# A change to a kernel

A Trainium2 kernel in Tile. Each change is traced through the code before it is run; then its result is given, and at the end why.

## The inputs

From the reference program:

~~~python
D_MODEL = 1024
BATCH = 1
SEQ = 1024
DEPTH = 2
N_MIXERS = 2
CONV_EXPAND = 2
CONV_WIDTH = D_MODEL * CONV_EXPAND
CONV_K = 3
HEAD_DIM = 64
HEADS_PER_GROUP = D_MODEL // HEAD_DIM
DILATED_GROUPS = ((128, 1), (512, 4), (2048, 16))
N_GROUPS = len(DILATED_GROUPS)
ATTN_WIDTH = HEADS_PER_GROUP * HEAD_DIM
QKV_COLS = N_GROUPS * 3 * ATTN_WIDTH
BLOCK = 128
N_BUCKETS = 32
MAX_DISTANCE = 2048
EPS = 1e-6
N_CONV_LAYERS = (DEPTH + 1) // 2
N_ATTN_LAYERS = DEPTH // 2
kernel_name = "hybrid_shortconv_dilated_attn_trunk"
_drawn_inputs = setup_inputs
def setup_inputs(seed: int = 0) -> dict:
    key = jax.random.key(seed)
    ks = jax.random.split(key, 12)
    f32 = jnp.float32
    nc, na = N_CONV_LAYERS, N_ATTN_LAYERS
    x = jax.random.normal(ks[0], (BATCH, SEQ, D_MODEL), f32)
    conv_norm = 1.0 + 0.1 * jax.random.normal(ks[1], (nc, D_MODEL), f32)
    conv_w_in = jax.random.normal(ks[2], (nc, D_MODEL, 4 * CONV_WIDTH), f32) * D_MODEL ** -0.5
    conv_w = jax.random.normal(ks[3], (nc, CONV_K, CONV_WIDTH), f32) * CONV_K ** -0.5
    conv_w_out = jax.random.normal(ks[4], (nc, CONV_WIDTH, D_MODEL), f32) * CONV_WIDTH ** -0.5
    attn_norm = 1.0 + 0.1 * jax.random.normal(ks[5], (na, D_MODEL), f32)
    attn_w_in = jax.random.normal(ks[6], (na, D_MODEL, QKV_COLS + ATTN_WIDTH), f32) * D_MODEL ** -0.5
    attn_q_gain = 1.0 + 0.1 * jax.random.normal(ks[7], (na, N_GROUPS, HEAD_DIM), f32)
    attn_k_gain = 1.0 + 0.1 * jax.random.normal(ks[8], (na, N_GROUPS, HEAD_DIM), f32)
    attn_w_out = jax.random.normal(ks[9], (na, ATTN_WIDTH, D_MODEL), f32) * ATTN_WIDTH ** -0.5
    rel_bias = 0.5 * jax.random.normal(ks[10], (N_BUCKETS, N_GROUPS * HEADS_PER_GROUP), f32)
    return {"x": x, "conv_norm": conv_norm, "conv_w_in": conv_w_in, "conv_w": conv_w,
            "conv_w_out": conv_w_out, "attn_norm": attn_norm, "attn_w_in": attn_w_in,
            "attn_q_gain": attn_q_gain, "attn_k_gain": attn_k_gain, "attn_w_out": attn_w_out,
            "rel_bias": rel_bias}
def setup_inputs(seed=0):
    import zlib
    import numpy as np
    out = dict(_drawn_inputs(seed))
    spreads = {}
    factors = {'attn_norm': 4.017, 'attn_q_gain': 8.0, 'attn_k_gain': 8.0}
    for name, (base, spread) in spreads.items():
        noise = np.random.default_rng([zlib.crc32(name.encode()), seed]).standard_normal(out[name].shape)
        drawn = base * np.exp(spread * noise) if base else spread * noise
        out[name] = __import__('jax').numpy.asarray(drawn.astype(out[name].dtype))
    for name, factor in factors.items():
        out[name] = (out[name] * factor).astype(out[name].dtype)
    return out
~~~

## The kernel

This version passes the check below. Parts that the changes do not touch are left out, as marked.

~~~python
import math
from contextlib import ExitStack
import numpy as np
import concourse.bass as bass
import concourse.tile as tile
from concourse import mybir
from concourse._compat import with_exitstack
F32 = mybir.dt.float32
F32R = mybir.dt.float32r
I32 = mybir.dt.int32
AF = mybir.ActivationFunctionType
OP = mybir.AluOpType
AX = mybir.AxisListType
PSUM = bass.MemoryType.PSUM
DRAM = bass.MemoryType.DRAM
P = 128
D = 1024
S = 1024
KT = D // P
HALF = 512
PAD = 64
E = 2048
NE = E // P
H = 16
HP = H // 2
G = 3
# ... lines 27 to 29 left out
def trunk(ctx: ExitStack, tc: tile.TileContext, a, out):
    nc = tc.nc
    consts = ctx.enter_context(tc.tile_pool(name="consts", bufs=1))
    dram = ctx.enter_context(tc.tile_pool(name="dram", bufs=1, space=DRAM))
    even = ctx.enter_context(tc.tile_pool(name="even", bufs=1, side="right"))
    nc.gpsimd.memset(even.tile([P, 8], F32, name="even"), 0.0)
    later = []
    def const(name, shape):
        t = consts.tile(shape, F32, name=name)
        later.append((t, name))
# ... lines 40 to 43 left out
    def raw_row(src):
        raw = wp.tile([P, 1024], F32, name="wraw", tag="wraw", bufs=2)
# ... lines 46 to 59 left out
    ident = const("ident", [P, P])
    cw = const("conv_w", [P, NE, 3])
# ... lines 62 to 73 left out
    sqacc = consts.tile([P, S], F32, name="sqacc")
# ... lines 75 to 77 left out
    def stats(hf, pool, tmp):
        h4 = slice(4 * hf, 4 * hf + 4)
        ps = pool.tile([P, HALF], F32, name="st", tag="st")
# ... lines 81 to 83 left out
    def spread(hf, src, pool):
        cs = slice(hf * HALF, hf * HALF + HALF)
        pb = pool.tile([P, HALF], F32, name="st", tag="st")
        for j in range(4):
            b = hf * 4 + j
            nc.tensor.transpose(pb[:, j * P:(j + 1) * P], src[:, b:b + 1].to_broadcast([P, P]), ident)
# ... lines 90 to 97 left out
    x1d = dram.tile([KT, P, S], F32, name="x1d")
# ... lines 99 to 102 left out
    qkd = dram.tile([HP, G, 2, P, S], F32, name="qkd")
    vd = dram.tile([HP, G, P, S], F32, name="vd")
    zd = dram.tile([HP, P, S], F32, name="zd")
    nld = dram.tile([HP, 2, S * 4], F32, name="nld")
    fd = dram.tile([HP, G, 2, S], F32, name="fd")
    ydc = dram.tile([2, NE, P, HALF], F32, name="ydc")
    def half(hf):
        return slice(hf * HALF, hf * HALF + HALF)
    with tc.tile_pool(name="wq", bufs=1) as wq, tc.tile_pool(name="sle", bufs=1) as sle, \
            tc.tile_pool(name="sl", bufs=1) as sl, \
            tc.tile_pool(name="fp", bufs=1, side="right") as fp, \
            tc.tile_pool(name="pp", bufs=3, space=PSUM) as pp, tc.tile_pool(name="cps", bufs=4, space=PSUM) as cps, tc.tile_pool(name="cst", bufs=1, space=PSUM) as cst:
        R2 = sqacc
        B, X = {}, {}
# ... lines 117 to 119 left out
        def ftile():
            t = fp.tile([P, HALF], F32, name="f", tag="f", bufs=12)
            return t
        def gtile():
            t = cp.tile([P, HALF], F32, name="g", tag="g", bufs=3)
            return t
        def raw_w(src, parts=1):
            t = wq.tile([P, 1024], F32, name="wr", tag="wr", bufs=2)
            for c in range(parts):
                cs = slice(c * 1024 // parts, (c + 1) * 1024 // parts)
                nc.sync.dma_start(t[:, cs], src[:, cs])
            return t
        def split_w(src):
            t = wq.tile([P, 2, HALF], F32R, name="ws", tag="ws", bufs=8)
# ... lines 134 to 136 left out
        def load_x(hf):
            for kt in range(KT):
                xt = X[hf, kt] = ftile()
                if kt % 4 == 0:
                    B[kt // 4, hf] = block("abfg"[2 * hf + kt // 4])
# ... lines 142 to 144 left out
                hi, lo = (B[kt // 4, hf][:, kt % 4, i] for i in range(2))
                nc.scalar.activation(hi, xt, AF.Copy, scale=g1[:, kt:kt + 1])
                nc.vector.scalar_tensor_tensor(lo, xt, g1[:, kt:kt + 1], hi.bitcast(F32), op0=OP.mult,
                                               op1=OP.subtract)
                if hf == kt == 0:
                    W[0] = [split_w(r0[:, :HALF])]
                if hf == 0 and kt == 1:
                    W[0].append(split_w(r0[:, HALF:]))
                if hf == 1:
                    square(0, kt)
        def square(hf, kt):
            cs = slice(hf * HALF, hf * HALF + HALF)
# ... lines 157 to 162 left out
        def mixed(T):
# ... lines 164 to 167 left out
            def put(n, i, t):
                if i == 0:
                    T[n] = block(" dcef"[n])
                nc.scalar.activation(T[n][:, i, 0], t, AF.Copy)
                nc.vector.tensor_tensor(T[n][:, i, 1], t, T[n][:, i, 0].bitcast(F32), op=OP.subtract)
            fourth = []
            for i in range(4):
# ... lines 175 to 177 left out
                put(1, i, a12)
                nc.vector.scalar_tensor_tensor(a22, a22, g1[:, i + 4:i + 5], a12, op0=OP.mult, op1=OP.subtract)
                put(2, i, a22)
                nc.vector.scalar_tensor_tensor(a11, a11, ng1[:, i:i + 1], a22, op0=OP.mult, op1=OP.add)
                put(3, i, a11)
                nc.vector.scalar_tensor_tensor(a21, a21, g1[:, i + 4:i + 5], a22, op0=OP.mult, op1=OP.subtract)
                fourth.append(a21)
                yield
            for i in range(4):
                put(4, i, fourth[i])
            yield
        rts = {}
        def row_stats(hf):
            cs = slice(hf * HALF, hf * HALF + HALF)
            ps = cst.tile([P, HALF], F32, name="st", tag="st")
# ... lines 193 to 196 left out
        def row_spread(hf):
            cs = slice(hf * HALF, hf * HALF + HALF)
            rt = rts[hf]
            pb = cst.tile([P, HALF], F32, name="st", tag="st")
            for j in range(4):
                nc.tensor.transpose(pb[:, j * P:(j + 1) * P], rt[:, j:j + 1].to_broadcast([P, P]), ident)
            nc.scalar.activation(R[:, cs], pb, AF.Copy)
            nc.scalar.activation(R2[:, cs], R[:, cs], AF.Square)
        def tables(v):
# ... lines 206 to 210 left out
            def use():
                pv = cst.tile([P, HALF], F32, name="st", tag="st")
# ... lines 213 to 222 left out
        def prepare(s1_, s2_):
            w = {}
            r1, r2 = raw_w(s1_, 2), raw_w(s2_, 2)
            lo_, up_ = slice(0, HALF), slice(HALF, 1024)
            def mix(x, y, op):
                t = wq.tile([P, HALF], F32, name="sr", tag="sr", bufs=3)
# ... lines 229 to 234 left out
            s1 = mix(r2[:, lo_], r2[:, up_], OP.add)
            s2 = mix(s1, r1[:, lo_], OP.subtract)
# ... lines 237 to 240 left out
            s3 = mix(r1[:, lo_], r2[:, lo_], OP.subtract)
# ... lines 242 to 245 left out
            s4 = mix(r1[:, up_], s2, OP.subtract)
            w[3] = split_w(s4)
            yield w
        def product(ps, w, b, new, end):
            for k in range(4):
                ws = slice(k * P, k * P + P)
                nc.tensor.matmul(ps, w[:, 0, ws], b[:, k, 0], start=new and k == 0, stop=False,
                                 skip_group_check=not new)
                nc.tensor.matmul(ps, w[:, 0, ws], b[:, k, 1], start=False, stop=False, skip_group_check=not new)
                nc.tensor.matmul(ps, w[:, 1, ws], b[:, k, 0], start=False, stop=end and k == 3,
                                 skip_group_check=not new)
# ... lines 257 to 263 left out
        def strassen(sources, pair, between, made):
# ... lines 265 to 267 left out
            for n in range(len(sources)):
                now = pair(n, w[n])
                nxt = prepare(*sources[n + 1]) if n + 1 < len(sources) else iter(())
                for at, (name, who) in enumerate(((1, now), (2, now), (4, last), (6, now), (5, now), (3, last), (7, now))):
# ... lines 272 to 274 left out
                    got = next(nxt, None)
                    if got is not None and len(w) == n + 1:
                        w.append(got)
# ... lines 278 to 280 left out
        with tc.tile_pool(name="rp", bufs=1, side="right") as rp, tc.tile_pool(name="cp", bufs=2, side="right") as cp, \
                tc.manual_schedule(engines={mybir.EngineType.PE}):
            R = rp.tile([P, S], F32, name="R")
            rel = cp.tile([33, G * H], F32, name="rel", tag="rel", bufs=1)
            VB, US, TS, SZ = {}, {}, {}, {}
            def vb_of(e):
                if e not in VB:
                    VB[e] = cp.tile([P, 2 + S], F32, name="vb", tag="vb")
                    nc.gpsimd.memset(VB[e][:, 0:2], 0.0)
                return VB[e]
            def gate_z(e, hf, z):
                nc.scalar.activation(z, z, AF.Silu)
                nc.gpsimd.tensor_tensor(z, z, R[:, half(hf)], op=OP.mult)
                SZ[e, hf] = z
            def taps(e, hf):
                t = gtile()
                o, vb = hf * HALF, VB[e]
                nc.scalar.activation(t, vb[:, o:o + HALF], AF.Copy, scale=cw[:, e, 0:1])
                nc.vector.scalar_tensor_tensor(t, vb[:, o + 1:o + 1 + HALF], cw[:, e, 1:2], t, op0=OP.mult, op1=OP.add)
                nc.vector.scalar_tensor_tensor(t, vb[:, o + 2:o + 2 + HALF], cw[:, e, 2:3], t, op0=OP.mult, op1=OP.add)
                TS[e, hf] = t
            def close(e, hf, b):
                t = TS[e, hf]
                nc.vector.tensor_tensor(t, b, t, op=OP.mult)
                nc.gpsimd.tensor_tensor(t, t, SZ[e, hf], op=OP.mult)
                nc.gpsimd.dma_start(ydc[hf, e], t)
            W = {}
            def products(k, hf, pool=cps):
                ps = pool.tile([P, HALF], F32, name="pp", tag="pp")
                for kt in range(KT):
                    w, b = W[k][kt // 4], B[kt // 4, hf]
                    ws = slice(kt % 4 * P, kt % 4 * P + P)
# ... lines 313 to 316 left out
            def evac(e, k, hf, ps):
                cs = half(hf)
# ... lines 319 to 327 left out
                else:
                    taps(e, hf)
                    close(e, hf, ps)
            def plain_w(e, k, parts):
                r = raw_w(a["conv_w_in"][e, k], parts)
                W[k] = [split_w(r[:, :HALF]), split_w(r[:, HALF:])]
            with tc.manual_schedule(engines={mybir.EngineType.Activation}):
                ps, T = {}, {}
                mix = mixed(T)
# ... lines 337 to 343 left out
                ps[2, 0] = products(2, 0)
                ps[0, 1] = products(0, 1)
                row_stats(0)
                for kt in range(KT):
                    square(1, kt)
                plain_w(0, 3, 2)
                ps[1, 1] = products(1, 1, pp)
                ps[2, 1] = products(2, 1, pp)
                row_spread(0)
                row_stats(1)
                for k in range(3):
                    evac(0, k, 0, ps[k, 0])
                next(mix)
                ps[3, 0] = products(3, 0, pp)
                row_spread(1)
                for k in range(3):
# ... lines 360 to 372 stand in the diff
                def p1():
                    v["x"] = pp.tile([P, HALF], F32, name="pp", tag="pp")
                    product(v["x"], w[1], B[0, 0], True, True)
                    v["m1"] = copied(v["x"])
                def p2():
                    z = cps.tile([P, HALF], F32, name="pp", tag="pp")
                    product(z, w[2], B[1, 0], True, True)
                    c11 = added(z, v["m1"])
                    if pr == 0:
                        nc.gpsimd.tensor_tensor(c11, c11, R2[:, half(0)], op=OP.mult)
                        US[e, 0] = c11
                    else:
                        nc.gpsimd.tensor_tensor(c11, c11, R[:, half(0)], op=OP.mult)
                        gate_z(e, 0, c11)
                def p6():
                    product(v["x"], w[6], T[2], False, True)
# ... lines 389 to 395 left out
                def p4():
                    product(v["x"], w[4], T[4], False, True)
                    if pr == 0:
                        nc.vector.tensor_tensor(vb_of(e)[:, 2:2 + HALF], v["x"], US[e, 0], op=OP.mult)
                        taps(e, 0)
                    else:
                        close(e, 0, v["x"])
                def p3():
                    product(v["z"], w[3], B[1, 1], False, True)
                    c12 = added(v["z"], v["u2"])
                    if pr == 0:
                        nc.gpsimd.tensor_tensor(c12, c12, R2[:, half(1)], op=OP.mult)
                        nc.vector.tensor_tensor(vb_of(e)[:, 2 + HALF:2 + S], v["c22"], c12, op=OP.mult)
                        taps(e, 1)
                    else:
                        nc.gpsimd.tensor_tensor(c12, c12, R[:, half(1)], op=OP.mult)
# ... lines 412 to 415 left out
            def between(n, at):
                e, pr = pairs[n]
                if at or pr:
# ... lines 419 to 425 left out
            strassen([[a["conv_w_in"][e, 2 * pr + i] for i in range(2)] for e, pr in pairs], pair, between,
                     lambda: next(mix))
        with tc.tile_pool(name="ev", bufs=1, side="right", reuse_waits="tile") as ev, tc.tile_pool(name="xb", bufs=1, side="right", reuse_waits="tile") as xb, \
                tc.tile_pool(name="sm", bufs=2, side="right", reuse_waits="tile") as sm, \
# ... lines 430 to 433 left out
            Y, part = {}, {}
            def parts_of(dst, i, src, scale=None):
                hi, lo = dst[:, i, 0], dst[:, i, 1]
                if scale is None:
                    nc.scalar.activation(hi, src, AF.Copy)
                    nc.vector.tensor_tensor(lo, src, hi.bitcast(F32), op=OP.subtract)
                else:
                    nc.scalar.activation(hi, src, AF.Copy, scale=scale)
                    nc.vector.scalar_tensor_tensor(lo, src, scale, hi.bitcast(F32), op0=OP.mult, op1=OP.subtract)
# ... lines 443 to 451 left out
            def x1_tile(hf, kt):
                t = ftile()
                nc.sync.dma_start(t, x1d[kt, :, half(hf)])
                return t
            B, T, V1, V3 = {}, {}, {}, {}
            WO, ps = {}, {}
            def chunk(hf, dt, q):
# ... lines 459 to 461 left out
                for k in range(4):
                    ws = slice(k * P, k * P + P)
# ... lines 464 to 466 left out
            def row(hf, dt):
                cs = half(hf)
# ... lines 469 to 474 left out
                if hf == 0:
                    if i == 0:
                        B[dt // 4, 0] = block("ef"[dt // 4])
                    parts_of(B[dt // 4, 0], i, x1, g2[:, dt:dt + 1])
# ... lines 479 to 512 left out
            for hf in range(2):
# ... lines 514 to 518 left out
                for n, dt in enumerate(order):
# ... lines 520 to 536 left out
            pairs = []
            for m in range(12):
                pairs += [("qk",) + units[2 * m], ("qk",) + units[2 * m + 1]]
                pairs += [("z", 2 * (m // 3 - 1))] if m in (3, 6) else []
                pairs += [("v", 2 * m)]
            pairs += [("z", 4), ("z", 6)]
# ... lines 543 to 553 left out
            def out_tile(which):
                return spare()[:, 2 * S + which * S:3 * S + which * S]
            due = {}
            def pair(n, w):
                p = pairs[n]
                kind = p[0]
                v, u = {}, {}
                def got(col, hf, t, ps=None):
                    cs = half(hf)
                    if kind == "qk":
# ... lines 564 to 566 left out
                        if "st" not in u:
                            u["st"] = sm.tile([P, 2, 32], F32, name="st", tag="st")
                        sq = ftile()
                        nc.scalar.activation(sq, t, AF.Square)
                        nc.vector.tensor_reduce(out=u["st"][:, col, hf * 16:(hf + 1) * 16],
                                                in_=sq.rearrange("p (c q) -> p c q", q=32), op=OP.add, axis=AX.X,
                                                apply_transpose=True)
                    elif kind == "v":
                        vt = spare()[:, col * S:col * S + S]
# ... lines 576 to 598 left out
                def norm():
                    pst = cst.tile([P, HALF], F32, name="st", tag="st")
                    nc.tensor.matmul(pst[:, :64], swap, u["st"].rearrange("p w c -> p (w c)"), start=True, stop=True)
# ... lines 602 to 632 left out
                def turn(col, q):
                    hp, g = units[p[1] + col]
                    vt = spare()[:, col * S + q * HALF:col * S + q * HALF + HALF]
# ... lines 636 to 638 left out
                    if q:
                        to = vd[hp, g].rearrange("(x q) (a f) -> a q x f", q=32, a=4)
                        for a in range(4):
                            nc.gpsimd.dma_start(to[a], o[32 * a:32 * a + 32].rearrange("q (x f) -> q x f", x=4))
# ... lines 643 to 647 left out
                def p1():
                    v["x"] = pp.tile([P, HALF], F32, name="pp", tag="pp")
                    product(v["x"], w[1], B[0, 0], True, True)
                    v["m1"] = copied(v["x"])
                def p2():
                    z = cps.tile([P, HALF], F32, name="pp", tag="pp")
                    product(z, w[2], B[1, 0], True, True)
# ... lines 655 to 667 left out
                def p3():
                    product(v["z"], w[3], B[1, 1], False, True)
# ... lines 670 to 693 left out
            def lower(i):
                if i == 0:
                    B[1, 1] = block("b")
                parts_of(B[1, 1], i, x1_tile(1, i + 4), g2[:, i + 4:i + 5])
            rest = {0: [(third, 0), (third, 1)], 1: [(third, 2)], 2: [(third, 3)], 3: [(fourth, 0), (fourth, 1)],
                    4: [(fourth, 2)], 5: [(fourth, 3), (lower, 0)], 6: [(lower, 1), (lower, 2)], 7: [(lower, 3)]}
            strassen([sources(p) for p in pairs], pair, between, lambda: None)
            for n in range(len(pairs), len(pairs) + 2):
                for at in range(7):
                    for f in due.pop((n, at), ()):
                        f()
    wp = ctx.enter_context(tc.tile_pool(name="wp", bufs=4, reuse_waits="tile"))
    with tc.tile_pool(name="sp", bufs=1, space=PSUM) as sp, tc.tile_pool(name="ptp", bufs=2, space=PSUM) as ptp, \
            tc.tile_pool(name="opp", bufs=2, space=PSUM) as opp, tc.tile_pool(name="pp1", bufs=1, space=PSUM) as pp1, \
            tc.tile_pool(name="sm", bufs=2, reuse_waits="tile") as sm, \
            tc.tile_pool(name="fbp", bufs=2, reuse_waits="tile") as fbp, \
            tc.tile_pool(name="ap", bufs=2, reuse_waits="tile") as ap, \
            tc.manual_schedule(engines={getattr(mybir.EngineType, e)
                                        for e in ("PE", "DVE", "Activation", "Pool", "SP")}):
# ... lines 713 to 719 stand in the diff
            for i in range(2):
                nc.sync.dma_start(QK[hp, g][i], qkd[hp, g, i])
        def load_z(hp):
            SZ[hp] = ap.tile([P, S], F32, name="sz", tag="sz", bufs=2)
            nc.sync.dma_start(SZ[hp], zd[hp])
        def load_v(hp, g):
            VS[hp, g] = ap.tile([P, P, 8], F32, name="V", tag="V", bufs=3)
# ... lines 727 to 732 stand in the diff
        turns = [0]
        def scores():
            turns[0] += 1
            return banks[turns[0] % 3]
        O = {}
        flip = [0]
        def copy(dst, src, s):
            flip[0] += 1
            if s == 0 and (flip[0] % 4 == 1 or flip[0] < 44):
                nc.vector.tensor_copy(dst, src)
            else:
                nc.scalar.activation(dst, src, AF.Copy)
        def attention(hp, g):
            u = {}
            lo, up = slice(0, 64), slice(64, 128)
            def prefetch():
                bt = []
                sk, w = ((sk0, 384), (sk1, 384), (sk2, 256))[g]
                for s in range(2):
                    b0 = ap.tile([P, 256], F32, name="bt", tag="bt", bufs=6)
                    rows = sk[2 * hp + s, 127:127 + P * w].rearrange("(i m) -> i m", m=w)
                    if g == 2:
# ... lines 755 to 761 stand in the diff
                u["nl"] = sm.tile([P, 8, 4], F32, name="nl", tag="nl", bufs=4)
# ... lines 763 to 769 stand in the diff
                    q, k = QK[hp, g]
                    ps = [scores() for _ in range(2)]
                    todo = []
                    flat = [t.rearrange("p a b -> p (a b)") for t in ps]
                    for n, j in enumerate(js) if g == 2 else ():
                        for h in range(2):
                            cols = slice((8 * h + j) * 64, (8 * h + j) * 64 + 64)
                            for s, hs in enumerate((lo, up)):
                                nc.tensor.matmul(flat[s][64 * h:64 * h + 64, n * 64:n * 64 + 64], q[hs, cols],
                                                 k[hs, cols], start=True, stop=True)
# ... lines 780 to 807 stand in the diff
                            exps.append((x, nm, L))
                            nc.vector.tensor_tensor_reduce(out=x, in0=flat[s][:, cols],
                                                           in1=u["bt"][s][:, bs], op0=OP.add, op1=OP.min, scale=-1.0,
                                                           scalar=3e38, accum_out=nm)
# ... lines 812 to 847 stand in the diff
                if g == 2:
                    nc.vector.tensor_copy(O[hp, g].rearrange("p (i a h r) -> p h r a i", a=2, h=2, r=4)[:, q],
                                          u["po", q].rearrange("p (r a i) -> p r a i", r=4, a=2))
                else:
                    nc.vector.tensor_copy(O[hp, g][:, half(q)], u["po", q])
            def store():
                if g == 0:
                    nc.gpsimd.dma_start(nld[hp, 0].rearrange("(b t e) -> t b e", b=8, e=4), u["nl"])
                else:
                    nc.gpsimd.dma_start(nld[hp, 1].rearrange("(n s f) -> s n f", n=2, f=16),
                                        u["nl"].rearrange("p (n c) e -> p n (c e)", n=2))
            def fetch_others(g):
                if g == 0:
                    ml[hp] = sm.tile([P, 2, 8, 4], F32, name="ml", tag="ml", bufs=2)
                for a, hs in enumerate((lo, up)):
                    nc.gpsimd.dma_start(ml[hp][hs, g].rearrange("p r e -> p (r e)"),
                                        nld[hp, g].rearrange("(i a k) -> a i k", a=2, k=32)[a])
            def weights():
                mls = ml[hp].rearrange("p g r e -> p r g e")
                nm = u["nl"][:, :, 0:2]
                f = sm.tile([P, 8, 3, 2], F32, name="f", tag="f", bufs=1)
                mx = sm.tile([P, 8, 1, 2], F32, name="mx", tag="mx", bufs=1)
                nc.vector.tensor_tensor(mx[:, :, 0], mls[:, :, 0, 0:2], mls[:, :, 1, 0:2], op=OP.min)
                nc.vector.tensor_tensor(mx[:, :, 0], mx[:, :, 0], nm, op=OP.min)
                nc.vector.tensor_tensor(f[:, :, 0:2], mx.to_broadcast([P, 8, 2, 2]), mls[:, :, :, 0:2], op=OP.subtract)
                nc.vector.tensor_tensor(f[:, :, 2], mx[:, :, 0], nm, op=OP.subtract)
                behind.append(lambda: nc.scalar.activation(f, f, AF.Exp))
                u["f"] = f, mx
            def shares():
                mls = ml[hp].rearrange("p g r e -> p r g e")
                L = u["nl"][:, :, 2:4]
                f, mx = u["f"]
                den = sm.tile([P, 8, 3, 2], F32, name="den", tag="den", bufs=1)
                fo = u["fo"] = sm.tile([P, 3, 2, 8], F32, name="fo", tag="fo", bufs=1)
# ... lines 882 to 887 left out
            def store_shares():
                for a, hs in enumerate((lo, up)):
                    nc.gpsimd.dma_start(fd[hp].rearrange("w s (i a r) -> a i w s r", a=2, r=8)[a], u["fo"][hs])
            def spread(w):
                fb = u["fb", w] = fbp.tile([P, S], F32, name="fb", tag="fb") if w else sqacc
                for s, hs in enumerate((lo, up)):
                    nc.gpsimd.dma_start(fb[hs], fd[hp, w, s][None, :].to_broadcast([64, S]))
            def scale(w):
                nc.vector.tensor_tensor(O[hp, w], O[hp, w], u["fb", w], op=OP.mult)
            def add(w):
                nc.gpsimd.tensor_tensor(O[hp, 1], O[hp, 1], O[hp, w], op=OP.add)
            def gate():
                nc.vector.tensor_tensor(SZ[hp], O[hp, 1], SZ[hp], op=OP.mult)
            def high():
                y2[hp] = parts_tile()
                nc.scalar.activation(y2[hp][:, 0], SZ[hp], AF.Copy)
            def low():
                nc.vector.tensor_tensor(y2[hp][:, 1], SZ[hp], y2[hp][:, 0].bitcast(F32), op=OP.subtract)
            def wide():
                for w in (2, 1, 0):
                    t = u["wide", w] = ap.tile([P, S], F32, name="qk", tag="qk", bufs=6)
# ... lines 909 to 914 left out
            def spread_last(hf):
                b0, b1, b2 = (scores().rearrange("p a b -> p (a b)") for _ in range(3))
                for w in (2, 1):
                    for r in range(8):
                        for a, b in enumerate((b0, b1)):
                            hs = slice(64 * a + 32 * hf, 64 * a + 32 * hf + 32)
                            nc.tensor.transpose(b.rearrange("p (w i r) -> p w r i", w=2, r=8)[:, w - 1, r],
                                                u["wide", w][hs, r * P:r * P + P], ident[hs, hs])
                mine = ident.rearrange("p (a h i) -> p h a i", a=2, h=2)[:, hf]
# ... lines 924 to 927 left out
                for w in (2, 1):
                    u["fb", w] = [b.rearrange("p (w i r) -> p w i r", w=2, r=8)[:, w - 1] for b in (b0, b1)]
            def last(hf, i):
                h, z = half(hf), SZ[hp][:, half(hf)]
                if i == 0:
                    for w in (2, 1):
                        for a, b in enumerate(u["fb", w]):
                            o = O[hp, w][:, h].rearrange("p (i a r) -> p a i r", a=2, r=8)[:, a]
                            nc.vector.tensor_tensor(o, o, b, op=OP.mult)
                    nc.vector.tensor_tensor(O[hp, 0][:, h], O[hp, 0][:, h], u["fb", 0], op=OP.mult)
                elif i == 1:
                    for w in (2, 0):
                        nc.vector.tensor_tensor(O[hp, 1][:, h], O[hp, 1][:, h], O[hp, w][:, h], op=OP.add)
                    nc.vector.tensor_tensor(z, O[hp, 1][:, h], z, op=OP.mult)
                    if hf == 0:
                        y2[hp] = [ap.tile([P, S], F32R, name="qk", tag="qk", bufs=6) for _ in range(2)]
                    nc.scalar.activation(y2[hp][0][:, h], z, AF.Copy)
                else:
                    nc.vector.tensor_tensor(y2[hp][1][:, h], z, y2[hp][0][:, h].bitcast(F32), op=OP.subtract)
            steps = []
            for q in range(2):
# ... lines 949 to 955 stand in the diff
            if g == 1:
                steps[-2].setdefault(0, []).append(lambda: fetch_others(0))
            elif g == 2:
                end.setdefault(1 if hp < 2 else 0, []).append(lambda: fetch_others(1))
            if g == 2:
                if hp == HP - 1:
                    steps[-2][3] = steps[-2].pop(LC)
                    end[3] = end.pop(LC)
                    todo = [(2, shares), (2, wide), (3, lambda: spread_last(0)), (3, lambda: last(0, 0)),
                            (3, lambda: last(0, 1))]
                    ending.update(turn=end.pop(LB)[0], weights=weights, spread=spread_last, last=last)
                else:
                    w, v, y = {0: (3, 11, 14), 1: (4, 11, 14), 2: (3, 10, 13)}.get(hp, (2, 9, 13))
                    todo = [(2, weights), (3, shares), (3, store_shares), (4, lambda: spread(2)),
                            (4, lambda: spread(1)), (4, lambda: spread(0)), (7, lambda: scale(2)),
                            (8, lambda: scale(1)), (8, lambda: add(2)), (9, lambda: scale(0)),
# ... lines 972 to 976 left out
                for lag, f in todo:
                    end.setdefault(lag, []).append(f)
            return steps, prefetch
        LB, LC = 2, 4
        LD = 15
        W, ending = {}, {}
        def dense(ps, kts, dt, hf, first, last):
            ws, cs = slice(dt * P, dt * P + P), half(hf)
            for kt in kts:
                whi, wlo = W[kt][:, 0], W[kt][:, 1]
                hi, lo = y2[kt] if kt == HP - 1 else (y2[kt][:, 0], y2[kt][:, 1])
                nc.tensor.matmul(ps, whi[:, ws], hi[:, cs], start=first and kt == kts[0], stop=False)
                nc.tensor.matmul(ps, whi[:, ws], lo[:, cs], start=False, stop=False)
# ... lines 990 to 993 left out
        def split(kt):
            W[kt] = parts_tile()
            nc.scalar.activation(W[kt][:, 0], raws[kt], AF.Copy)
        def split_low(kt):
            nc.vector.tensor_tensor(W[kt][:, 1], raws[kt], W[kt][:, 0].bitcast(F32), op=OP.subtract)
        def residual(dt, hf):
            nc.sync.dma_start(acc[dt][:, half(hf)], x1d[dt, :, half(hf)])
        def bank(name):
            if name in ("pd", "po"):
                return (pp1 if name == "pd" else opp).tile([P, HALF], F32, name=name, tag=name)
            t = scores() if name == "ps" else ptp.tile([P, 4, P], F32, name=name, tag=name)
            return t.rearrange("p a b -> p (a b)")
        sums, behind = [], []
        def some(kts, dt, hf, name):
            ps = bank(name)
            dense(ps, kts, dt, hf, True, True)
            sums.append((ps, acc[dt][:, half(hf)]))
# ... lines 1011 to 1014 left out
        steps, at = [], {}
        for un in units:
            st, prefetch = attention(*un)
            at[un] = len(steps), prefetch
            steps += st
        begins, extra = {}, {}
        for un, (k, prefetch) in at.items():
            begins.setdefault(max(-1, k - 6), []).extend([prefetch, lambda un=un: loads(*un)])
        tiles = [(dt, hf) for hf in range(2) for dt in range(KT)]
        def when(k, f, *x):
            begins.setdefault(k, []).append(lambda: f(*x))
# ... lines 1026 to 1029 left out
        for i, (dt, hf) in enumerate(tiles):
            when(31 + i, residual, dt, hf)
        for r in range(3):
            k0 = at[2 * r + 2, 0][0] + LD + (r == 0)
            k = k0
            for i, (dt, hf) in enumerate(tiles):
                late = k >= len(steps)
                name = "pd"
                if late:
                    name = {5: "ps", 7: "ps", 9: "pt", 10: "pt", 11: "po", 12: "po", 14: "pt", 15: "pt"}.get(i, "pd")
                extra.setdefault(k, []).append(lambda r=r, dt=dt, hf=hf, name=name:
                                               some((2 * r, 2 * r + 1), dt, hf, name))
                k += (i % 2 if i < 13 else 0) if late else 1
        for kt in range(KT):
            k = (at[kt // 2 * 2 + 2, 0][0] + 3 if kt < 6 else len(steps) - 8) + kt % 2
            when(k - 5 - kt % 2, fetch, kt)
            when(k, split, kt)
            when(k + 2, split_low, kt)
        when(len(steps), ending["turn"])
        when(len(steps), ending["weights"])
        for f in begins.pop(-1):
            f()
        k = 0
        while k < len(steps) + LC - 1 or any(x >= k for x in extra):
            add_sums()
# ... lines 1055 to 1060 stand in the diff
                behind.pop()()
            for f in extra.get(k, ()):
                f()
            for f in begins.get(k, ()):
                f()
            while behind:
                behind.pop()()
            k += 1
        def close(ps, dt, hf):
            x = acc[dt][:, half(hf)]
            nc.vector.tensor_tensor(x, ps, x, op=OP.add)
            nc.sync.dma_start(out[dt, :, half(hf)], x)
        last = ending["last"]
        add_sums()
        first = [(dt, hf, bank(name)) for (dt, hf), name in zip(tiles, ("po", "po", "pd", "pt", "pt"))]
        for dt, hf, ps in first:
            dense(ps, (6,), dt, hf, True, False)
# ... lines 1078 to 1080 left out
        for dt, hf, ps in first:
            dense(ps, (7,), dt, hf, False, True)
        last(1, 1)
        for dt, hf, ps in first[:2]:
            close(ps, dt, hf)
        last(1, 2)
        for dt, hf, ps in first[2:]:
            close(ps, dt, hf)
        for i, (dt, hf) in enumerate(tiles[5:]):
            ps = bank(("ps", "ps", "ps", "po", "po", "pd", "pt", "pt", "ps", "ps", "ps")[i])
# ... lines 1091 to 1096 left out
def onehots():
# ... lines 1098 to 1100 left out
    for v, (step, dil, ok) in enumerate([
# ... lines 1102 to 1105 left out
        row = np.where(ok, t5_bucket(np.clip(step, 0, 128) * dil), 32)
# ... lines 1107 to 1112 left out
def kernel(x, conv_norm, conv_w_in, conv_w, conv_w_out, attn_norm, attn_w_in, attn_q_gain, attn_k_gain, attn_w_out,
# ... lines 1114 to 1118 left out
    wi = np.asarray(conv_w_in)[0].reshape(D, 4, NE, P)
# ... lines 1120 to 1125 left out
    arrays = {
# ... lines 1127 to 1129 left out
        "conv_w_in": f(wi[:, [2, 1, 3, 0]].reshape(KT, P, 4, NE, P).transpose(3, 2, 1, 0, 4).reshape(NE, 4, P, D)),
        "conv_w": f(np.asarray(conv_w)[0].reshape(3, NE, P).transpose(2, 1, 0)),
# ... lines 1132 to 1140 left out
        "ident": np.eye(P, dtype=np.float32),
# ... lines 1142 to 1146 left out
    o = nc.dram_tensor("out_x", (KT, P, S), F32, kind="ExternalOutput").ap()
# ... lines 1148 to 1150 left out
    return f(r.results[0]["out_x"].reshape(D, S).T).reshape(1, S, D)
~~~

## The check

Each version is built for the chip and then run in the instruction-level simulator with its race detector on. The run must end, and the outputs must be finite and agree with the reference within bounds. A version can fail by a data race, a semaphore race, a deadlock, NaN or inf, wrong values, a read of memory that it has not written, or a refusal by the build. The simulator fills memory that was never written with NaN and refuses most reads of bytes that still belong to an earlier tile. Tile gives a tile its slot at its first write; tiles of one tag take their slots in the order in which the code first writes them, while other ready work may be reordered; a deadlock over slots is found when the kernel is built.

## Change 1, to the kernel above

~~~diff
--- before.py
+++ after.py
@@ -360,13 +360,16 @@
                     evac(0, k, 1, ps[k, 1])
                 evac(0, 3, 0, ps[3, 0])
                 evac(0, 3, 1, products(3, 1))
-            for k in range(4):
+            for k in range(2):
                 plain_w(1, k, 2)
-                if k < 3:
+                next(mix)
+                if k == 0:
                     next(mix)
                 for hf in range(2):
                     evac(1, k, hf, products(k, hf))
-            pairs = [(e, pr) for e in range(2, NE) for pr in range(2)]
+                    if k:
+                        taps(1, hf)
+            pairs = [(e, pr) for e in range(1, NE) for pr in range(2)][1:]
             def pair(n, w):
                 e, pr = pairs[n]
                 v = {}
@@ -713,7 +716,7 @@
         def parts_tile():
             t = ap.tile([P, 2, S], F32R, name="y2", tag="y2", bufs=7)
             return t
-        QK, VS, SZ, y2, part, ml = {}, {}, {}, {}, {}, {}
+        QK, VS, WS, SZ, y2, part, ml = {}, {}, {}, {}, {}, {}, {}
         acc = [ap.tile([P, S], F32, name="acc", tag=f"acc{dt}", bufs=1) for dt in range(KT)]
         def loads(hp, g):
             QK[hp, g] = [ap.tile([P, S], F32, name="qk", tag="qk", bufs=6) for _ in range(2)]
@@ -727,6 +730,11 @@
             for q in range(2):
                 nc.sync.dma_start(VS[hp, g][:, 64 * q:64 * q + 64].rearrange("p a b -> p (a b)"),
                                   vd[hp, g, :, half(q)])
+            if g < 2:
+                t = WS[hp, g] = ap.tile([P, P + 1, 8], F32, name="W", tag="W", bufs=2)
+                t = t.rearrange("p a b -> p (a b)")
+                nc.sync.dma_start(t[:64, 1:S + 1], vd[hp, g, 64:])
+                nc.sync.dma_start(t[64:, :S], vd[hp, g, :64])
         banks = [sp.tile([P, 4, P], F32, name="ps", tag=f"ps{i}") for i in range(3)]
         for t in banks:
             nc.vector.memset(t, 0.0)
@@ -755,7 +763,9 @@
                         for hs in (lo, up):
                             nc.sync.dma_start(b0[hs, :64], rows[:64, :64])
                     else:
-                        nc.sync.dma_start(b0, rows[:, :256])
+                        nc.sync.dma_start(b0[lo], rows[:64, :256])
+                        nc.sync.dma_start(b0[up, 64:], rows[64:128, 64:256])
+                        nc.sync.dma_start(b0[up, :64], rows[64:128, 192:256])
                     bt.append(b0)
                 u["bt"] = bt
             def begin():
@@ -763,7 +773,7 @@
             def nml(j, s):
                 return u["nl"][:, j, s:s + 1], u["nl"][:, j, 2 + s:3 + s]
             def make(js, first):
-                c, xs, pts, exps = [], [], [], []
+                c, xs, pts, exps, pt = [], [], [], [], []
                 def A():
                     if first:
                         begin()
@@ -780,28 +790,26 @@
                         todo.append((slice(n * 64, n * 64 + 64), j, slice(0, 64)))
                         if n % 2 == 0:
                             c.append((n // 2, j, 2 * j, True, True))
+                    x0 = 0
                     for n, j in enumerate(js) if g < 2 else ():
                         alone = j == 0 if g == 0 else j < 4
-                        x0, nk = 2 * n, 1 if alone else 2
                         b = 2 * (j % 4) + j // 4 if g == 1 else j
-                        vb = [b] if alone else [b - 1, b]
-                        kv = slice(vb[0] * P, (b + 1) * P)
-                        for s, hs in enumerate((lo, up)):
-                            out_ = ps[s][:, x0:x0 + nk].rearrange("p a b -> p (a b)")
-                            if alone:
-                                nc.tensor.matmul(out_, q[hs, b * P:(b + 1) * P], k[hs, kv], start=True, stop=True)
-                        if not alone:
-                            for h in range(2):
+                        w = P if alone else 192
+                        if alone:
+                            for s, hs in enumerate((lo, up)):
+                                nc.tensor.matmul(flat[s][:, x0:x0 + P], q[hs, b * P:(b + 1) * P],
+                                                 k[hs, b * P:(b + 1) * P], start=True, stop=True)
+                        else:
+                            for h, to, at_, m in ((0, 0, -P, 192), (1, 64, -64, P), (1, 0, 64, 64)):
                                 for s, hs in enumerate((lo, up)):
-                                    nc.tensor.matmul(ps[s][64 * h:64 * h + 64, x0:x0 + 2].rearrange("p a b -> p (a b)")
-                                                     [:, 64 * h:64 * h + 192],
+                                    nc.tensor.matmul(flat[s][64 * h:64 * h + 64, x0 + to:x0 + to + m],
                                                      q[hs, b * P + 64 * h:b * P + 64 * h + 64],
-                                                     k[hs, kv.start + 64 * h:kv.start + 64 * h + 192],
-                                                     start=True, stop=True)
-                        todo.append((slice(x0 * P, (x0 + nk) * P), j, slice(0 if nk == 2 else 128, 256)))
-                        c.extend((x0 + i, j, vb[i], i == 0, i == nk - 1) for i in range(nk))
+                                                     k[hs, b * P + at_:b * P + at_ + m], start=True, stop=True)
+                        todo.append((slice(x0, x0 + w), j, slice(128, 256) if alone else slice(0, 192)))
+                        c.append((x0, j, b, alone))
+                        x0 += w
                     for s in range(2):
-                        xs.append(ap.tile([P, 4, P], F32, name="xs", tag="xs", bufs=6))
+                        xs.append(ap.tile([P, 3, P], F32, name="xs", tag="xs", bufs=6))
                         for cols, j, bs in todo:
                             nm, L = nml(j, s)
                             x = xs[s].rearrange("p a b -> p (a b)")[:, cols]
@@ -812,36 +820,78 @@
                 def E():
                     for x, nm, L in exps:
                         nc.scalar.activation(x, x, AF.Exp, bias=nm, scale=-1.0, accum_out=L)
+                def corners():
+                    if g == 2:
+                        return
+                    for s in range(2):
+                        pt.append(ptp.tile([P, 4, P], F32, name="pt", tag="pt"))
+                    n = 0
+                    for x0, j, b, alone in c:
+                        if not alone:
+                            for h, hs in enumerate((lo, up)):
+                                for s in range(2):
+                                    x = xs[s].rearrange("p a b -> p (a b)")
+                                    to = (lo, up)[h ^ s]
+                                    nc.tensor.matmul(pt[s].rearrange("p a b -> p (a b)")
+                                                     [to, 256 + 64 * n:256 + 64 * n + 64],
+                                                     x[hs, x0:x0 + 64], ident[hs, hs], start=True, stop=True)
+                            n += 1
                 def B():
-                    n = len(c)
+                    n = len(c) * P + sum(64 for x in c if g < 2 and not x[3])
                     for s in range(2):
-                        pt = ptp.tile([P, 4, P], F32, name="pt", tag="pt")
-                        for i in range(n):
-                            nc.tensor.transpose(pt[:, i], xs[s][:, c[i][0]], ident)
-                        pts.append(ap.tile([P, 4, P], F32, name="pts", tag="pts", bufs=6))
-                        copy(pts[s][:, :n], pt[:, :n], s)
+                        x = xs[s].rearrange("p a b -> p (a b)")
+                        if g == 2:
+                            pt.append(ptp.tile([P, 4, P], F32, name="pt", tag="pt"))
+                        for i in range(len(c)):
+                            x0 = i * P if g == 2 else c[i][0] + (0 if c[i][3] else 64)
+                            nc.tensor.transpose(pt[s][:, i], x[:, x0:x0 + P], ident)
+                        pts.append(ap.tile([P, 3, P], F32, name="pts", tag="pts", bufs=6))
+                        copy(*(y.rearrange("p a b -> p (a b)")[:, :n] for y in (pts[s], pt[s])), s)
                 def C():
+                    V = VS[hp, g]
+                    first = set()
                     for q in ((0, 1) if g == 2 else (js[0] // 4,)):
                         if js[0] == 0 or (g < 2 and js[0] == 4):
                             u["po", q] = opp.tile([P, HALF], F32, name="po", tag="po")
-                    V = VS[hp, g]
-                    for i, (x, j, vb, f, l) in enumerate(c):
-                        for a in range(2) if g == 2 else ():
-                            for s, hs in enumerate((lo, up)):
-                                for h in range(2):
-                                    rows = slice(64 * h, 64 * h + 64)
-                                    nc.tensor.matmul(u["po", h][hs, (vb + a) * 64:(vb + a) * 64 + 64],
-                                                     V[rows, hs, vb + a], pts[s][rows, i, 64 * a:64 * a + 64],
-                                                     start=True, stop=True)
-                        for s, hs in enumerate((lo, up)) if g < 2 else ():
+                            first = {0, 1}
+                    if g == 2:
+                        for i, (x, j, vb, f, l) in enumerate(c):
+                            for a in range(2):
+                                for s, hs in enumerate((lo, up)):
+                                    for h in range(2):
+                                        rows = slice(64 * h, 64 * h + 64)
+                                        nc.tensor.matmul(u["po", h][hs, (vb + a) * 64:(vb + a) * 64 + 64],
+                                                         V[rows, hs, vb + a], pts[s][rows, i, 64 * a:64 * a + 64],
+                                                         start=True, stop=True)
+                    else:
+                        def put(s, hs, j, qs, w, p):
                             po = u["po", j // 4][hs]
                             po = po.rearrange("p (s c) -> p c s", c=4) if g == 1 else \
                                 po.rearrange("p (b t) -> p b t", b=4)
-                            nc.tensor.matmul(po[:, j % 4], V[:, hs, vb], pts[s][:, i], start=f, stop=l)
+                            nc.tensor.matmul(po[:, j % 4, qs], w, p, start=s in first, stop=True,
+                                             skip_group_check=True)
+                            first.discard(s)
+                        n = 256
+                        for x0, j, b, alone in c:
+                            if not alone:
+                                w = WS[hp, g].rearrange("p a b -> p (a b)")
+                                for h, qs in enumerate((lo, up)):
+                                    for s, hs in enumerate((lo, up)):
+                                        rs = (lo, up)[h ^ s]
+                                        p = pts[s].rearrange("p a b -> p (a b)")[rs, n:n + 64]
+                                        if s:
+                                            b0 = 512 + b + (1 if h else -1)
+                                            put(s, hs, j, qs, w[rs, b0:b0 + 505:8], p)
+                                        else:
+                                            put(s, hs, j, qs, V[rs, hs, b - 1 + h], p)
+                                n += 64
+                        for i, (x0, j, b, alone) in enumerate(c):
+                            for s, hs in enumerate((lo, up)):
+                                put(s, hs, j, slice(0, P), (V if alone else WS[hp, g])[:, hs, b], pts[s][:, i])
                     if js[-1] == 7 or (g < 2 and js[-1] == 3):
                         for q in ((0, 1) if g == 2 else (js[0] // 4,)):
                             finish(q)
-                return [A, B, C, E]
+                return [A, B, C, E, corners]
             def finish(q):
                 if q == 0:
                     O[hp, g] = ap.tile([P, S], F32, name="o", tag="o", bufs=5)
@@ -949,7 +999,7 @@
                 for js in ([[2 * q, 2 * q + 4, 2 * q + 1, 2 * q + 5]] if g == 2 else
                            [[4 * q, 4 * q + 1], [4 * q + 2, 4 * q + 3]]):
                     st = make(js, not steps)
-                    steps.append({lag: [f] for lag, f in zip((0, LB, LC, "exps"), st)})
+                    steps.append({lag: [f] for lag, f in zip((0, LB, LC, "exps", "corners"), st)})
             end = steps[-1]
             if g < 2:
                 end.setdefault(1, []).append(store)
@@ -1055,6 +1105,9 @@
             for lag in (0, 1, LC, 3, *range(LC + 1, 17), LB):
                 for f in steps[k - lag].get(lag, ()) if 0 <= k - lag < len(steps) else ():
                     f()
+                if lag == 0 and LB <= k < len(steps) + LB:
+                    for f in steps[k - LB].get("corners", ()):
+                        f()
             for f in steps[k].get("exps", ()) if k < len(steps) else ():
                 f()
             while behind:
~~~

### Trace

1. The diff, hunk by hunk.
- Conv, e=1: `plain_w` and `evac` only for k=0,1, with `taps(1, hf)` added; `pairs` now begins at (1,1). Touches tags `g` and `vb`, and the calls `next(mix)`.
- `WS` dict; `load_v` adds tag `W`, [128,129,8], bufs=2, two SP DMAs from `vd`.
- `bt`: three DMAs, upper half rearranged.
- `A`: 192 score columns per block; `xs` and `pts` shrink to [128,3,128].
- New `corners`: 64×64 matmuls into `pt[s]`, columns 256 upward.
- `C`: `put` writes `po`, `start` only while `s in first`.
- Step loop: `corners` of step k−2 is issued after lag 0.

2. Conv hunk. `next(mix)` ran 3 times before; now 2 + 1 = 3, so `made` still takes the fifth yield. Is `VB[1]` written before `taps`? The k=1 branch of `evac` is left out. `TS[1,0]` and `TS[1,1]` hold two of three `g` slots. `close(1,0)` comes in `p4` of `last` during n=1, and `taps(2,0)` only during n=2, so a slot is free by then. The body of `between` is left out.

3. `WS` contents. With flat index 8d+b, partitions 0–63 hold V[64+p, d, b−1] at indices 1..1024, and partitions 64–127 hold V[p−64, d, b] at 0..1023. Unwritten: lower index 0, lower 1025 upward, upper 1024 upward. `WS[:, hs, b]` is read only when not alone: b=1..7 for g=0, b=1,3,5,7 for g=1, so indices run 1..1023. The corner read `w[lo, b0:b0+505:8]` with b=7, h=1 has b0=520, 64 elements, last index 1024, which `t[:64, 1:S + 1]` writes. The read on `up` ends at 512+6+504=1022. No unwritten byte is touched.

4. `W` slots. Two slots serve g=0,1, so (hp+1,g) waits for the last `C` of (hp,g). `V` with three slots for three groups waits in the same `load_v` for that same `C`, if units run hp-major; the unit order and the call of `load_v` are left out. Space: +2×4128 = 8256 B, −2×6×512 = 6144 B, net about +2.1 KiB; the total cannot be formed.

5. Scores and bias. For h=0, columns 0:192 are keys bP−128..bP+63, matching `rows[:64, :256]` columns 0:192. For h=1, columns 64:192 are keys bP−64..bP+63 (bias m=64..191, from `b0[up, 64:]`), and columns 0:64 are keys bP+64..bP+127 (m=192..255, from `b0[up, :64]`). Alone blocks use 128:256, intact on both halves. js=[0,1], g=0: x0=0 then 128, end 320; js=[2,3]: 0 then 192, end 384, which equals the width of `xs`. Row tile s writes only bank `ps[s]`. Every column read by `tensor_tensor_reduce` is written in the same step.

6. `B`. g=0, js=[0,1]: n=256+64=320; transposes fill 0:256, corners fill 256:320 on both partition halves (`to` takes lo and up over h). js=[2,3]: n=384, corners 256:384. g=1, js=[0,1]: no corners, n=256. g=2: n=256, `x0 = i * P`. The copies read written bytes only. The two `pt` slots are freed by the copies of the previous iteration, which need nothing issued later.

7. Values in `put`. s=0: `V[lo, lo, b-1]` and `V[up, lo, b]` are the corner keys for h=0 and h=1. s=1, h=0: `w[up, 512+b-1+8d]` is the lower half of block b−1; h=1: `w[lo, 512+b+1+8d]` is the upper half of block b. The partitions match `to = (lo, up)[h ^ s]`. Columns 64:192 of `xs` pair with `WS[:, hs, b]`: upper b−1, then lower b.

8. Written-bits. The Trainium skill, "PSUM — Partial Sum Buffer", states that a starting matmul clears the bits of the whole bank on the quadrants it writes, and that a later one overwrites where clear and adds where set. g=0, q=0: the corner (j=1,h=0,s) starts; (h=1,s) overwrites; the full j=0 overwrites; the full j=1 adds onto its corners. js=[2,3] has `first` empty: corners overwrite cleared columns, full products add. g=1, js=[0,1]: the first full `put` per s starts; strided columns set only their own bits. The sums come out right.

9. Row tiles in `corners`. Operands `x[hs]` and `ident[hs, hs]` fix the row tile at 64h. Bank `pt[0]` receives row tile 0 on partitions 0–63 and row tile 64 on partitions 64–127; `pt[1]` the reverse. Two row tiles now share one bank, two instructions apart, with no wait between them. The quadrants are disjoint, so this violates the per-bank wording of the rule but not the measured bank × quadrant case. It stays a possible conflict.

10. Row tiles in the corner `put`s. All four write the single bank `u["po", j // 4]`. For g=0, j=1:
- h=0,s=0: rows 0–63, `po` partitions 0–63, columns 128:192
- h=0,s=1: rows 64–127, partitions 64–127, columns 128:192
- h=1,s=0: rows 64–127, partitions 0–63, columns 192:256
- h=1,s=1: rows 0–63, partitions 64–127, columns 192:256

The first and third are different row tiles writing the same bank and the same quadrants 0–1; the second and fourth likewise on quadrants 2–3. The four occupy four distinct 64×64 array tiles. The Trainium skill, "TensorE: Matmul & The Clock Gate", states that matmuls on distinct tiles run concurrently, starting a few nanoseconds apart; in-order start and end does not stop the overlap. The PSUM page cited in step 8 also states that row tiles of one tiling mode may not access a bank together, that software must synchronise them, and that such writes to one bank × quadrant raised the collision error.

11. Does anything order them? They follow each other on the PE queue with no other engine's work between, and Tile gives two TensorE instructions queue order only. The columns are disjoint, so no byte dependency arises either. The g=2 branch keeps `rows` h on its own bank `u["po", h]`; the removed g<2 matmul used all 128 rows. The new loop has neither protection, and `skip_group_check=True` concerns the accumulation group, not bank access. No printed line closes this.

12. Weighing. Indices, initialisation, bits and slots close in steps 3 to 8. The unordered row-tile writes remain: first possibly in `corners` at k=2 (same bank, different quadrants), then on every schedule in `C` at k=4 for the first non-alone block (same bank and quadrants). A refusal for space or at the build is possible but rests on nothing printed. The forecast is a PSUM bank conflict between row tiles, reported as a race; a pass would require the detector not to model this rule.

Verdict before the run: it fails with a data race (chance of passing: 36 in 100).

### Result

The version failed with a data race.

~~~text
PsumBankConflict: PSUM bank conflict (core 0): PE WRITE(po_13164) and the earlier PE WRITE(po_13164) both use PSUM bank 5, partitions 0-31, and nothing orders them: the earlier instruction is PE instruction #6996 and engine PE is only synchronized with PE instructions through #6983. PSUM collision: two Tensor Engine matmuls from different row tiles (stationary operands at SBUF partitions 0 and 64, tiling mode 64x64) write the same PSUM bank quadrant (partitions 0-63 and 0-63) without ordering. The PE array runs different row tiles of one tiling mode concurrently; on trn2 this is NRT error 1004 (PSUM_COLLISION) at 4 or more fp32 columns per matmul and silently wrong sums at 1-2 columns.
Prior Instruction I-13165 :  PE Matmult wait:S[DMAHW6_49]>=944 out=[dt.float32@po_13164_set+128:[[512, 64], [1, 64]]] in=[dt.float32@pts_13076_set+256:[[384, 64], [1, 64]], dt.float32@V_13022_set:[[1024, 64], [8, 64]]] start_tensor_calc=True stop_tensor_calc=True tile_size=(64, 64) tile_position=(0, 0) 
Current Instruction I-13167 :  PE Matmult out=[dt.float32@po_13164_set+192:[[512, 64], [1, 64]]] in=[dt.float32@pts_13076_set+24832:[[384, 64], [1, 64]], dt.float32@V_13022_set+65537:[[1024, 64], [8, 64]]] start_tensor_calc=False stop_tensor_calc=True tile_size=(64, 64) tile_position=(64, 0) 
~~~

## Trying a fix

Step 10 found this: I-13165 (rows 0, `po` columns 128:192) and I-13167 (rows 64, 192:256) are its h=0 and h=1 `put`s for s=0. Each half of `po` needs one row tile, so corners must sit on rows `hs`; bank `pt[h]` keeps `corners` clear.

~~~diff
--- before.py
+++ after.py
@@ -832,6 +832,6 @@
                                 for s in range(2):
                                     x = xs[s].rearrange("p a b -> p (a b)")
-                                    to = (lo, up)[h ^ s]
-                                    nc.tensor.matmul(pt[s].rearrange("p a b -> p (a b)")
+                                    to = (lo, up)[s]
+                                    nc.tensor.matmul(pt[h].rearrange("p a b -> p (a b)")
                                                      [to, 256 + 64 * n:256 + 64 * n + 64],
                                                      x[hs, x0:x0 + 64], ident[hs, hs], start=True, stop=True)
@@ -878,11 +878,10 @@
                                 for h, qs in enumerate((lo, up)):
                                     for s, hs in enumerate((lo, up)):
-                                        rs = (lo, up)[h ^ s]
-                                        p = pts[s].rearrange("p a b -> p (a b)")[rs, n:n + 64]
-                                        if s:
-                                            b0 = 512 + b + (1 if h else -1)
-                                            put(s, hs, j, qs, w[rs, b0:b0 + 505:8], p)
+                                        p = pts[h].rearrange("p a b -> p (a b)")[hs, n:n + 64]
+                                        if s != h:
+                                            b0 = 512 * s + b + (1 if h else -1)
+                                            put(s, hs, j, qs, w[hs, b0:b0 + 505:8], p)
                                         else:
-                                            put(s, hs, j, qs, V[rs, hs, b - 1 + h], p)
+                                            put(s, hs, j, qs, V[hs, hs, b - 1 + h], p)
                                 n += 64
                         for i, (x0, j, b, alone) in enumerate(c):
~~~

Corner `put`s now pair rows 0 with `po` partitions 0–63 and rows 64 with 64–127; `corners` gives bank `pt[h]` row tile h alone. For h != s, `w` is read at 2..512 below and 512..1022 above, all written. Widths, tiles and instruction counts stay. The remaining risks are a conflict between the 64-row and 128-row matmuls in `po`, and wrong values that the first fault hid; both look smaller than the chance of a pass. Chance of passing: 83 in 100.

The patched version passed the check.

The run confirms that no `put` pair from two row tiles of one tiling mode meets on one quadrant any more, and that the new corner operands give right values; the patched version was not run on a chip. The patch cures the fault: it adds no wait and gives up nothing of the change. The old `corners` had drawn no report; its edit also moves each corner to the rows and the bank whose copy in `pts[h]` the new `put` reads, so the two edits go together. The check reported no conflict between the 64-row and the 128-row matmuls in `po` either. Corner `put`s still share one `po` bank across quadrants.

## Why change 1 failed

The rule comes from the message and from the Trainium skill, "PSUM — Partial Sum Buffer": different row tiles of one tiling mode must not write one bank × quadrant unsynchronised. Before the change the g<2 products read all 128 rows, and the g=2 ones had `u["po", h]`, one bank per row tile.

A chip would be harmed too: the page measured error 1004 from 4 fp32 columns up, and these matmuls write 64. Page and message differ on one point: the page also quotes a vendor rule per whole bank, the message checks quadrants. The patched version still shares a bank across quadrants, in `put`; not run on a chip.

The trace in hindsight. The forecast was right. Step 10 decided it, and step 11 holds: nothing orders the pair.

The doubt of step 9 is settled for the checker only: a step's `corners` comes at lag 2, before its `C` at lag 4, and drew no report in the failing run. That these fall at k=2 and k=4, as step 12 has it, rested on the left-out unit order. The patched version gives each row tile of `corners` its own bank, so the doubt no longer applies there. The space doubt of steps 4 and 12 is settled, since the build accepted the kernel. Step 2 rested on the left-out k=1 branch of `evac` and body of `between`; step 4 rested on the left-out unit order and call of `load_v`.

To carry over. When a change splits a 128-row matmul into smaller row tiles, list row tile, PSUM bank and output quadrants for all matmuls that only queue order separates. Writes of two row tiles of one tiling mode to the same bank × quadrant can collide even on disjoint columns unless they are synchronised, and PE queue order alone does not separate them.
